# A change to a kernel

A Trainium2 kernel in Tile. Each change is traced through the code before it is run; then its result is given, and at the end why.

## The inputs

From the reference program:

~~~python
D_MODEL = 2048
BATCH = 1
SEQ = 256
DEPTH = 1
ATTN_WIDTH = D_MODEL // 2
HEAD_DIM = 64
N_DIFF_HEADS = ATTN_WIDTH // (2 * HEAD_DIM)
SSM_WIDTH = D_MODEL // 2
SSM_GROUP = 16
N_SSM_GROUPS = SSM_WIDTH // SSM_GROUP
SSM_STATE = 64
D_FF = -(-8 * D_MODEL // (3 * 256)) * 256
IN_COLS = 3 * ATTN_WIDTH + SSM_WIDTH + 2 * D_MODEL
Q_BLOCK = 128
EPS = 1e-6
DT_MIN = 1e-3
DT_MAX = 1e-1
NEG_INF = -1e30
kernel_name = "hybrid_diffattn_s5_gated_block"
_first_inputs = setup_inputs
_narrow_inputs = setup_inputs
~~~

The reference program's inputs, by name, type and shape:

~~~text
x: float32 [1, 256, 2048]
w_in: float32 [1, 2048, 8192]
lambda_q1: float32 [1, 64]
lambda_k1: float32 [1, 64]
lambda_q2: float32 [1, 64]
lambda_k2: float32 [1, 64]
subln_w: float32 [1, 128]
ssm_a_re: float32 [1, 64, 64]
ssm_a_im: float32 [1, 64, 64]
ssm_log_dt: float32 [1, 64]
ssm_b_re: float32 [1, 64, 64, 16]
ssm_b_im: float32 [1, 64, 64, 16]
ssm_c_re: float32 [1, 64, 16, 64]
ssm_c_im: float32 [1, 64, 16, 64]
ssm_d: float32 [1, 64, 16]
w_glu: float32 [1, 1024, 1024]
b_glu: float32 [1, 1024]
w_attn_branch: float32 [1, 1024, 2048]
w_ssm_branch: float32 [1, 1024, 2048]
w_out: float32 [1, 2048, 2048]
norm_mix_pre: float32 [1, 2048]
norm_mix_post: float32 [1, 2048]
w_ffn_gate: float32 [1, 2048, 5632]
w_ffn_up: float32 [1, 2048, 5632]
w_ffn_down: float32 [1, 5632, 2048]
norm_ffn_pre: float32 [1, 2048]
norm_ffn_post: float32 [1, 2048]
~~~

## The kernel

This version passes the check below. Parts that the changes do not touch are left out, as marked.

~~~python
import math
from contextlib import ExitStack
import concourse.bass as bass
import concourse.tile as tile
from concourse import mybir
from concourse.masks import make_identity
from concourse._compat import with_exitstack
F32 = mybir.dt.float32
F32R = mybir.dt.float32r
BF16 = mybir.dt.bfloat16
I32 = mybir.dt.int32
AF = mybir.ActivationFunctionType
ALU = mybir.AluOpType
AX = mybir.AxisListType
PSUM = bass.MemoryType.PSUM
P = 128
S = 256
DM = 2048
DFF = 5632
NH = 8
NG = 8
EPS = 1e-6
LAM_INIT = 0.8 - 0.6 * math.exp(0.0)
SIDE = 1.4
class InOrder:
    def __init__(self, tc, engine, pin):
        self.tc, self.engine, self.pin = tc, engine, pin
    def __getattr__(self, name):
        f = getattr(self.engine, name)
        def call(*a, **kw):
            ins = f(*a, **kw)
            return self.tc.keep_in_program_order(ins) if self.pin[0] else ins
        return call
class Block:
    def __init__(self, name, nk, load, lhs, evac, order=None, pre=None, post=None,
                 budget=0.0, alloc=None, mm=None, ensure=None, before=None):
        self.name, self.nk, self.load, self.lhs, self.evac = name, nk, load, lhs, evac
        self.order, self.pre, self.post, self.budget = order, pre, post, budget
        self.alloc, self.mm, self.ensure = alloc, mm, ensure
        self.before = before or {}
        self.sets, self.pairs = None, {}
def bank_order(nk, head=1, tail=2):
    steps = []
    banks = [(t, c) for t in range(2) for c in range(2)]
    if head:
        steps.append([(k, t, c) for t, c in banks for k in range(head)])
    for k in range(head, nk - tail):
        steps.append([(k, t, c) for t, c in banks])
    if tail:
        steps.append([(k, t, c) for t, c in banks for k in range(nk - tail, nk)])
    return steps
# ... lines 52 to 63 left out
        if tail:
            for c in range(2):
                steps.append([(k, t, c) for k in range(nk - tail, nk)])
    return steps
@with_exitstack
def hybrid_block_kernel(
    ctx: ExitStack,
    tc: tile.TileContext,
    x, w_in, lambda_q1, lambda_k1, lambda_q2, lambda_k2, subln_w,
    ssm_a_re, ssm_a_im, ssm_log_dt, ssm_b_re, ssm_b_im, ssm_c_re, ssm_c_im, ssm_d,
    w_glu, b_glu, w_attn_branch, w_ssm_branch, w_out, norm_mix_pre, norm_mix_post,
    w_ffn_gate, w_ffn_up, w_ffn_down, norm_ffn_pre, norm_ffn_post, out,
):
    nc = tc.nc
    pin = [True]
    V, A, T = (InOrder(tc, e, pin) for e in (nc.vector, nc.scalar, nc.tensor))
    G = nc.gpsimd
    dram = ctx.enter_context(tc.tile_pool(name="dram", bufs=1, space=bass.MemoryType.DRAM))
    stack_u = dram.tile([NG, 2, 3, 32, 2, S], F32, name="stack_u")
    stack_b = dram.tile([NG, 2, 3, 32, 2, 2, P], F32, name="stack_b")
    x, out = x[0], out[0]
    w_in, w_glu, w_wa, w_ws, w_out = w_in[0], w_glu[0], w_attn_branch[0], w_ssm_branch[0], w_out[0]
    w_g, w_u, w_d = w_ffn_gate[0], w_ffn_up[0], w_ffn_down[0]
    const = ctx.enter_context(tc.tile_pool(name="const", bufs=1))
    tpool = ctx.enter_context(tc.tile_pool(name="tpool", bufs=2))
    b8 = ctx.enter_context(tc.tile_pool(name="b8", bufs=6))
    acc_pool = ctx.enter_context(tc.tile_pool(name="acc", bufs=4, space=PSUM))
    side_pool = ctx.enter_context(tc.tile_pool(name="side", bufs=2, space=PSUM))
    ring = ctx.enter_context(tc.tile_pool(name="ring", bufs=1))
    gap = ctx.enter_context(tc.tile_pool(name="gap", bufs=1))
    phase = ctx.enter_context(ExitStack())
    mixp = phase.enter_context(tc.tile_pool(name="mixp", bufs=1))
    late = {}
    uid = [0]
    def nm(s):
        uid[0] += 1
        return f"{s}_{uid[0]}"
    def side():
        return side_pool.tile([P, 512], F32, tag="side", name=nm("side"))
    def side2():
        return side_pool.tile([P, 2, 512], F32, tag="side2", name=nm("side2"), bufs=1)
    cyc = dict(n=0, t=None)
    def side4():
        cyc["n"] += 1
        if cyc["n"] % 4 == 3:
            cyc["t"] = side2()
        return side() if cyc["n"] % 4 in (1, 2) else cyc["t"][:, 1 if cyc["n"] % 4 == 0 else 0, :]
    def big8(dtype=F32, shape=(P, 2048)):
        return b8.tile(list(shape), dtype, tag="b8", name=nm("b8"))
    def small(shape, tag, dtype=F32, bufs=1, pool=None):
        return (pool or mixp).tile(list(shape), dtype, tag=tag, name=nm(tag), bufs=bufs)
    class Scratch:
        def __init__(self, pieces):
            self.t = pieces
            self.at = [0] * len(pieces)
            self.tags = {}
        def tile(self, shape, dtype=F32, tag=None, name=None, bufs=1):
            n = 1
            for d in shape[1:]:
                n *= d
            key = (tag, n)
            if tag is None or key not in self.tags:
                i = next(i for i, a in enumerate(self.at) if a + n <= self.t[i].shape[1])
                self.tags[key] = (i, self.at[i])
                self.at[i] += n
            i, a = self.tags[key]
            v = self.t[i][:shape[0], a:a + n]
            if len(shape) == 3:
                v = v.rearrange("p (a b) -> p a b", a=shape[1])
            return v
    ga = gap.tile([P, 2, 2, 1024], F32, name="ga")
    flat = []
    state = dict(loaded=0, split=0, cap=None, pair=False)
    sums = ga[:, 0].rearrange("p a b -> p (a b)")
    raws, his, los = {}, {}, {}
    def do_load(i):
        blk, k = flat[i]
        if blk.sets:
            kind, kk = blk.sets[k]
            if kind == "D":
                r = ring.tile([P, 1, 1024], F32, tag="raw", name=nm("raw"), bufs=4)
                blk.load(kk, r)
                raws[i] = r[:, 0, :]
            elif kk not in blk.pairs:
                pair = [ga[:, 1, a, :].unsqueeze(1) for a in range(2)]
                for a, r in enumerate(pair):
                    blk.load(kk + a, r)
                blk.pairs[kk] = [r[:, 0, :] for r in pair]
                state["pair"] = True
            return 1
        if late.get("ffn") and i % 8 in (4, 6) and (blk.name != "down" or k >= 8):
            r = big8(shape=(P, 2, 1024))
            blk.load(k, r)
            raws[i], raws[i + 1] = r[:, 0, :], r[:, 1, :]
            return 2
        r = ring.tile([P, 1, 1024], F32, tag="raw", name=nm("raw"), bufs=4)
        blk.load(k, r)
        raws[i] = r[:, 0, :]
        return 1
    def do_split(i):
        blk, k = flat[i]
        if late and i % 5 >= 3:
            h = late["pool"].tile([P, 1024], F32R, tag="hi", name=nm("hi"), bufs=2)
            l = late["pool"].tile([P, 1024], F32R, tag="lo", name=nm("lo"), bufs=2)
        else:
            h = ring.tile([P, 1024], F32R, tag="hi", name=nm("hi"), bufs=3)
            l = ring.tile([P, 1024], F32R, tag="lo", name=nm("lo"), bufs=3)
        if i == 0:
            first_split(h, l, raws.pop(0))
            his[i], los[i] = h, l
            return
        if blk.ensure:
            blk.ensure(k)
        if blk.sets and blk.sets[k][0] != "D":
            kind, kk = blk.sets[k]
            r1, r2 = blk.pairs[kk]
            raw = dict(R2=r2, B1=r1[:, 0:512], T13=sums[:, 0:1024], T24=sums[:, 1024:2048])[kind]
        else:
            raw = raws.pop(i)
        his[i], los[i] = h, l
        h, l = h[:, 0:raw.shape[1]], l[:, 0:raw.shape[1]]
        A.copy(h, raw)
        V.tensor_tensor(l, raw, h.bitcast(F32), op=ALU.subtract)
        if blk.sets and blk.sets[k][0] == "B1":
            do_sums()
            state["pair"] = False
    def do_sums():
        pair = ga[:, 1].rearrange("p a (c n) -> p a c n", c=2)
        b21, b22 = pair[:, 1, 0], pair[:, 1, 1]
        t1, t3, t2, t4 = (sums[:, 512 * n:512 * n + 512] for n in range(4))
        V.tensor_tensor(sums[:, 0:1024].rearrange("p (a n) -> p a n", a=2), pair[:, :, 1], pair[:, 0], op=ALU.subtract)
        V.tensor_tensor(t2, b22, t1, op=ALU.subtract)
        V.tensor_tensor(t4, b21, t2, op=ALU.subtract)
    def ensure(i):
        ahead = min(i + (4 if late else 2 if i else 1), len(flat) - 1)
        hi_i = ahead if state["cap"] is None else min(ahead, state["cap"])
        last = min(ahead + (8 if late.get("ffn") else 4), len(flat) - 1)
        def loads():
            while state["loaded"] <= last:
                blk, k = flat[state["loaded"]]
                if blk.sets and blk.sets[k][0] == "R2" and state["pair"]:
                    break
                state["loaded"] += do_load(state["loaded"])
        loads()
        while state["split"] <= hi_i:
            do_split(state["split"])
            state["split"] += 1
            loads()
    def cap(blk, n, start=False):
        state["cap"] = None if n is None else blk.base + n
        if start:
            pin[0] = True
    def unpin():
        pin[0] = False
    tasks = []
    def pump(budget):
        was, pin[0] = pin[0], False
        while budget > 0 and tasks:
            try:
                r = next(tasks[0][1])
                if r == "switch":
                    tasks.append(tasks.pop(0))
                else:
                    budget -= r
            except StopIteration:
                tasks.pop(0)
        pin[0] = was
        return budget
    carry = [0.0]
    def drain(name):
        while any(n == name for n, _ in tasks):
            try:
                if next(tasks[0][1]) == "switch":
                    tasks.append(tasks.pop(0))
            except StopIteration:
                tasks.pop(0)
    def run_block(blk, base):
        if blk.pre:
            blk.pre()
        accs = blk.alloc() if blk.alloc else {
            (t, c): acc_pool.tile([P, 512], F32, tag="acc", name=nm("acc"))
            for t in range(2) for c in range(2)}
        seen = {}
        total = {}
        for st in blk.order:
            for m in st:
                key = blk.akey(m) if hasattr(blk, "akey") else (m[1], m[2])
                total[key] = total.get(key, 0) + 1
        queued = []
        for n_st, st in enumerate(blk.order):
            if n_st in blk.before:
                blk.before[n_st]()
            ensure(base + max(m[0] for m in st))
            for m in st:
                k, t, c = m
                key = blk.akey(m) if hasattr(blk, "akey") else (t, c)
                n = seen.get(key, 0)
                seen[key] = n + 1
                first, last = n == 0, n + 1 == total[key]
                h, l = his[base + k], los[base + k]
                if base == 0 and k < 3:
                    queued.append((accs[key], blk.lhs(k, t), h, l, slice(c * 512, c * 512 + 512), first, k))
                elif blk.mm:
                    blk.mm(m, accs, h, l, first, last)
                else:
                    xh, xl = blk.lhs(k, t)
                    ps = accs[key]
                    cs = slice(c * 512, c * 512 + 512)
                    T.matmul(ps, xh, h[:, cs], start=first, stop=False)
                    T.matmul(ps, xh, l[:, cs], start=False, stop=False)
                    T.matmul(ps, xl, h[:, cs], start=False, stop=last)
                if last:
                    blk.evac(key, accs)
            queued.sort(key=lambda q: (q[6], q[4].start))
            for n in range(3):
                for ps, x2, h, l, cs, first, _ in queued:
                    T.matmul(ps, x2[n // 2], (l if n == 1 else h)[:, cs], start=first and n == 0, stop=False)
            if base == 0 and st[0][0] == 1:
                pin[0] = False
            queued.clear()
            carry[0] += blk.budget * len(st) / 4.0
# ... lines 285 to 290 left out
    def load_std(w, col):
        def f(k, r):
            nc.sync.dma_start(
                r, w[k * P:(k + r.shape[1]) * P, col:col + 1024].rearrange("(a p) c -> p a c", p=P))
        return f
    ident = const.tile([P, P], F32, name="ident")
    make_identity(nc, ident)
    identb = const.tile([P, P], BF16, name="identb")
    maskb = const.tile([P, P], BF16, name="maskb")
    half = const.tile([P, 4], F32, name="half")
    V.memset(half, -0.5)
    def transpose(dst, src, rows=P):
        T.transpose(dst, src, ident[:rows, :rows])
    xT_h = tpool.tile([P, 16, S], F32R, tag="T16", name="xT_h")
    xT_l = tpool.tile([P, 16, S], F32R, tag="T16", name="xT_l")
    xn = [big8(), big8()]
    wrow = const.tile([16, P], F32, name="wrow")
    A.dma_start(wrow, norm_mix_pre[0].rearrange("(a p) -> a p", p=P))
    prow = const.tile([96, P], F32, name="prow")
# ... lines 310 to 318 left out
    def load_x(cb):
        for t in range(2):
            nc.sync.dma_start(xn[t][:, cb * 512:cb * 512 + 512],
                              x[t * P:(t + 1) * P, cb * 512:cb * 512 + 512])
    def load_x0(cc):
        for t in range(2):
            nc.sync.dma_start(xn[t][:, cc:cc + 256], x[t * P:(t + 1) * P, cc:cc + 256])
    load_x0(0)
    A.activation(const.tile([P, 1], F32, name="pretab"), half[:, :1], AF.Identity)
    warm = big8(BF16, (P, P))
    V.memset(warm, 0.0)
    def warm_up(n):
        for _ in range(n):
            T.matmul(wps[:, :P], warm, warm, start=True, stop=True)
    wps = side()
    warm_up(20)
    wmix = const.tile([P, 16], F32, name="wmix")
# ... lines 336 to 338 left out
    par = const.tile([P, 96], F32, name="par")
    wffn, bglu, dT, are, aim = (par[:, a:b] for a, b in ((0, 16), (16, 24), (24, 32), (32, 64), (64, 96)))
    ssx = const.tile([P, 2, 4], F32, name="ssx")
    def x_transposes(kk):
        ps = side4()
        for j in range(2):
            for t in range(2):
                k = 2 * kk + j
                transpose(ps[:, j * S + t * P:j * S + t * P + P], xn[t][:, k * P:(k + 1) * P])
        return ps
    def x_hi(k, ps):
        c = k % 2 * S
        A.activation(xT_h[:, k, :], ps[:, c:c + S], AF.Identity, scale=wmix[:, k:k + 1])
    def x_lo(k, ps):
        c = k % 2 * S
        V.scalar_tensor_tensor(xT_l[:, k, :], ps[:, c:c + S], wmix[:, k:k + 1],
                               xT_h[:, k, :].bitcast(F32), op0=ALU.mult, op1=ALU.subtract)
    def x_piece(kk):
        ps = x_transposes(kk)
        for k in (2 * kk, 2 * kk + 1):
            x_hi(k, ps)
            x_lo(k, ps)
    def make_rstd(ss, n, tag, inv):
        ms = const.tile([P, n], F32, name=nm(tag + "m"))
        V.tensor_scalar(ms, ss, inv, EPS, op0=ALU.mult, op1=ALU.add)
        r = const.tile([P, n], F32, name=nm(tag))
        G.tensor_tensor(r, ms, half[:, :n], op=ALU.pow)
        return r
    hold = {}
    def x_norm(i):
        if 0 <= i < 8:
            t, cb = i % 2, i // 2
            tc.keep_in_program_order(A.activation(
                small([P, 512], "prob", bufs=2), xn[t][:, cb * 512:cb * 512 + 512], AF.Square,
                accum_out=ssx[:, t, cb:cb + 1]))
        if i == 7:
            tot = const.tile([P, 2], F32, name="ssxt")
            V.tensor_reduce(tot, ssx, axis=AX.X, op=ALU.add)
            hold["rstd"] = make_rstd(tot, 2, "rstdx", 1.0 / DM)
    def dve_exp(dst, src, n, pool):
        M = 12582912.0 + 127.0
        t = {k: pool.tile([P, n], F32, tag=f"ex{k}", name=nm("ex")) for k in "xkrp"}
# ... lines 381 to 390 left out
    def dve_sincos(s_out, c_out, th, n, pool):
        M = 12582912.0
        t = {k: pool.tile([P, n], F32, tag=f"sc{k}", name=nm("sc")) for k in "qnzsca"}
# ... lines 394 to 398 left out
        def trunc(v, bits):
            f = struct.unpack("<I", struct.pack("<f", v))[0]
            f &= ~((1 << (24 - bits)) - 1)
            return struct.unpack("<f", struct.pack("<I", f))[0]
# ... lines 403 to 435 left out
    def prep():
# ... lines 437 to 440 left out
        fl = lambda t_: t_.rearrange("p a b -> p (a b)")
        pp = Scratch([ga.rearrange("p a b c -> p (a b c)"), fl(small([P, 4, S], "sre")), fl(small([P, 4, S], "sim"))])
        braw = [big8(shape=(32, 2048)) for _ in range(2)]
        for ap, r, n in rows:
            G.dma_start(prow[r:r + n, :], ap)
        for t_, ap in zip(braw, (ssm_b_re, ssm_b_im)):
            G.dma_start(t_, ap[0].rearrange("(a g) p h -> a (g p h)", g=2))
        cn = [mixp.tile([P, NG, 64], F32, name=nm("cn")) for _ in range(2)]
        for t_, ap in zip(cn, (ssm_c_re, ssm_c_im)):
            G.dma_start(t_, ap[0].rearrange("(a g) h p -> (g h) a p", g=8))
        ldt = pp.tile([32, 2], F32, name="ldt")
        G.dma_start(ldt, ssm_log_dt[0].rearrange("(a g) -> a g", g=2))
        lamv = pp.tile([P, 4, 64], F32, name="lamv")
        for j, ap in enumerate((lambda_q1, lambda_k1, lambda_q2, lambda_k2)):
            G.dma_start(lamv[:, j, :], ap.broadcast_to([P, 64]))
        subw = const.tile([P, P], F32, name="subw")
# ... lines 457 to 461 left out
        ldx = pp.tile([32, 2, 64], F32, name="ldx")
        V.tensor_copy(ldx, ldt.unsqueeze(2).broadcast_to([32, 2, 64]))
        ps = side()
        transpose(ps[:, :32], ldx.rearrange("a g p -> a (g p)"), 32)
        e_in = pp.tile([P, 34], F32, name="e_in")
        V.tensor_copy(e_in[:, 0:32], ps[:, :32])
        lm = pp.tile([P, 2, 64], F32, name="lm")
        V.tensor_tensor(lm, lamv[:, 0:4:2, :], lamv[:, 1:4:2, :], op=ALU.mult)
        V.tensor_reduce(e_in[:, 32:34], lm, axis=AX.X, op=ALU.add)
        e1 = pp.tile([P, 34], F32, name="e1")
        dve_exp(e1, e_in, 34, pp)
        yield 2.0
        nlam = const.tile([P, 1], F32, name="nlam")
# ... lines 475 to 480 left out
        adt = pp.tile([P, 32], F32, name="adt")
        V.tensor_tensor(adt, are, dt, op=ALU.mult)
        rr = mixp.tile([P, 32], F32, name="rr")
# ... lines 484 to 486 left out
        th = pp.tile([P, 8, 32], F32, name="th")
# ... lines 488 to 491 left out
        sn = pp.tile([P, 8, 32], F32, name="sn")
        cs = pp.tile([P, 8, 32], F32, name="cs")
        fl = lambda t_: t_.rearrange("p a b -> p (a b)")
        yield from dve_sincos(fl(sn), fl(cs), fl(th), 256, pp)
        w = [pp.tile([P, 32], F32, name=nm("cw")) for _ in range(6)]
# ... lines 497 to 521 left out
        bb = [mixp.tile([P, 32, 16], F32, name=nm("bb")) for _ in range(2)]
        bc = lambda c_: c_.unsqueeze(1).broadcast_to([P, 16, 32])
        tmp = [pp.tile([P, 16, 32], F32, name=nm("bt")) for _ in range(2)]
        for o, (c0, c1, op) in enumerate(((cre, cim, ALU.subtract), (cim, cre, ALU.add))):
            V.tensor_tensor(tmp[0], bps[0], bc(c0), op=ALU.mult)
            V.tensor_tensor(tmp[1], bps[1], bc(c1), op=ALU.mult)
# ... lines 528 to 530 left out
        for base, levels in ((0, 4), (4, 3)):
            c_ = mixp.tile([P, 32, 1 << levels], F32, name=nm("tabc"))
            s_ = mixp.tile([P, 32, 1 << levels], F32, name=nm("tabs"))
# ... lines 534 to 539 left out
            t1 = pp.tile([P, 32, 8], F32, tag="tt1", name=nm("tt1"))
            t2 = pp.tile([P, 32, 8], F32, tag="tt2", name=nm("tt2"))
            for l in range(levels):
                n = 1 << l
                pc = cs[:, base + l, :].unsqueeze(2).broadcast_to([P, 32, n])
                ps_ = sn[:, base + l, :].unsqueeze(2).broadcast_to([P, 32, n])
                G.tensor_tensor(t1[:, :, :n], c_[:, :, :n], pc, op=ALU.mult)
                G.tensor_tensor(t2[:, :, :n], s_[:, :, :n], ps_, op=ALU.mult)
# ... lines 548 to 553 left out
        hold.update(bb=bb, tabs=tabs, cn=cn)
        blkB, blkC = [], []
        for i in range(2):
            blkB.append([mixp.tile([P, 4, 32], F32, name=nm("blkB")) for _ in range(2)])
            blkC.append([mixp.tile([P, 4, 32], F32, name=nm("blkC")) for _ in range(2)])
            for t_ in blkB[i] + blkC[i]:
                G.memset(t_, 0.0)
        hold.update(blkC=blkC)
        yield 0.1
        bh, bl = (ga[:, i, :, :].rearrange("p a (c o q) -> p (a c) o q", c=4, o=2) for i in range(2))
        for gg in range(NG // 2):
            ps = side()
# ... lines 566 to 576 left out
            yield 0.7
        for n, t_ in enumerate((bh, bh, bl)):
            for j in range(4):
                nc.sync.dma_start(stack_b[:, j // 2, n, :, j % 2].rearrange("g q o n -> q g o n"), t_[32 * j:32 * j + 32])
                yield 0.2
    def table(hh):
# ... lines 583 to 587 left out
        up = lambda t_: t_[:, :, P:S].rearrange("p j (a b) -> p j a b", b=16)
        lo = lambda t_: t_[:, sl, :].unsqueeze(2).broadcast_to([P, 2, 8, 16])
        hi = lambda t_: t_[:, sl, :].unsqueeze(3).broadcast_to([P, 2, 8, 16])
        G.tensor_tensor(up(tcs), hi(ca), lo(cb), op=ALU.mult)
        G.tensor_tensor(t2, hi(sa), lo(sb), op=ALU.mult)
# ... lines 593 to 597 left out
    def mirror(tcs, tss):
        A.copy(tcs[:, :, 0:P], tcs[:, :, S - 1:P - 1:-1])
        A.mul(tss[:, :, 0:P], tss[:, :, S - 1:P - 1:-1], -1.0)
    def u_parts():
        un = hold["u"]
        uT = big8(shape=(P, 8, S))
        hold["yT"] = uT
        uh, ul = big8(shape=(P, 8, S)), big8(shape=(P, 8, S))
        for kk in range(4):
            ps = side()
            for j in range(2):
                for t in range(2):
                    k = 2 * kk + j
                    transpose(ps[:, j * S + t * P:j * S + t * P + P],
                              un[:, t * 1024 + k * P:t * 1024 + (k + 1) * P])
            ks = slice(2 * kk, 2 * kk + 2)
            fl = lambda t_: t_[:, ks, :].rearrange("p a b -> p (a b)")
            A.copy(fl(uT), ps)
            A.copy(fl(uh).bitcast(F32R), ps)
            V.tensor_tensor(fl(ul), ps, fl(uh), op=ALU.subtract)
            yield 0.6
        for n, t_ in enumerate((uh, ul, uh)):
            for j in range(4):
                nc.sync.dma_start(stack_u[:, j // 2, n, :, j % 2].rearrange("g q n -> q g n"), t_[32 * j:32 * j + 32])
                yield 0.3
    def ssm():
# ... lines 624 to 626 left out
        def finish(g, bC, sre, sim):
            yp = side()
            for o, st in enumerate((sre, sim)):
                for j in range(4):
                    T.matmul(yp[32 * j:32 * j + 32, :S], bC[o][:, j, :], st[:, j, :],
                             start=(o == 0), stop=(o == 1), skip_group_check=True)
            V.scalar_tensor_tensor(uT[:, g, :], uT[:, g, :], dT[:, g:g + 1], yp[:, :S],
                                   op0=ALU.mult, op1=ALU.add)
        def group(g):
            cn, bC = hold["cn"], hold["blkC"][g % 2]
            ps = side()
            for o in range(2):
                cd = small([P, 2, 64], "cdup")
                A.copy(cd, cn[o][:, g, :].unsqueeze(1).broadcast_to([P, 2, 64]))
                transpose(ps[:, o * P:(o + 1) * P], cd.rearrange("p a b -> p (a b)"))
            for o in range(2):
# ... lines 643 to 648 left out
        def fetch(hh):
            g, hf = hh // 2, hh % 2
            got = []
            for st, tag in ((stack_u, "us"), (stack_b, "bs")):
                raw = small([96, 2, S], tag + "f", bufs=1)
                nc.sync.dma_start(raw, st[g, hf].rearrange("s q j n -> (s q) j n" if tag == "us" else "s q j o n -> (s q) j (o n)"))
                t_ = small([96, 2, S], tag, F32R)
                A.copy(t_, raw)
                got.append(t_)
            hold["stack"] = got
        def bu_mm(hf):
            us, bs = hold.pop("stack")
            bu = side2()
            for o in range(2):
                for jj in range(2):
                    T.matmul(bu[:, jj, o * S:(o + 1) * S], bs[:, jj, o * P:(o + 1) * P], us[:, jj, :],
                             start=(o == 0), stop=True, skip_group_check=True)
            return bu
        pend = None
# ... lines 668 to 672 left out
        for hh in range(2 * NG):
# ... lines 674 to 678 left out
            if hh + 1 < 2 * NG:
                nxt = table(hh + 1)
            if hf == 1 and g + 1 < NG:
                yield from group(g + 1)
            tA, tB, tC, tD = (small([P, 2, S], "ss" + n) for n in "ABCD")
# ... lines 684 to 724 left out
        finish(*pend)
        y1h, y1l = big8(F32R, (P, 8, S)), big8(F32R, (P, 8, S))
        hold["y1"] = (y1h, y1l)
        yield 0.4
# ... lines 729 to 731 left out
        tc.keep_in_program_order(A.activation(const.tile([P, 1], F32, name="presig"), half[:, :1], AF.Sigmoid))
# ... lines 733 to 736 left out
    def attn():
        q, k, v = hold["q"], hold["k"], hold["v"]
        yh = big8(F32R, (P, 8, S))
        yl = big8(F32R, (P, 8, S))
        hold["ya"] = (yh, yl)
        live = {}
        def s_qk(h):
            ps = side()
            for i, src in enumerate((q, k)):
                for t in range(2):
                    transpose(ps[:, i * S + t * P:i * S + t * P + P],
                              src[:, t * 1024 + h * P:t * 1024 + (h + 1) * P])
            qk = small([P, 2, S], "qk")
            A.copy(qk.rearrange("p a b -> p (a b)"), ps)
            live["qk", h] = qk
            yield 0.1
        off = (0, 256)
        def s_soft(h):
# ... lines 755 to 757 left out
            for t in range(2):
                n = (t + 1) * P
                for c in range(2):
                    cr = slice(64 * c, 64 * c + 64)
                    T.matmul(sc[t][:, c, :], qk[cr, 0, t * P:(t + 1) * P], qk[cr, 1, 0:n],
                             start=(t == 0), stop=False, skip_group_check=True)
            for t in range(2):
                for c in range(2):
                    T.matmul(sc[t][:, c, t * P:t * P + P], identb, maskb,
                             start=False, stop=(t == 1), skip_group_check=True)
            mx = small([P, 2, 2], "mx", bufs=2)
            for t in range(2):
# ... lines 770 to 784 left out
        def s_a(h):
            p_, sm = live["p", h], live.pop(("sm", h))
            rs = small([P, 2, 2], "rs", bufs=2)
            V.reciprocal(rs, sm)
            V.tensor_tensor(rs[:, :, 1], rs[:, :, 1], hold["nlam"].broadcast_to([P, 2]), op=ALU.mult)
            for t in range(2):
                n = (t + 1) * P
                p0, p1 = (p_[:, off[t] + c * n:off[t] + (c + 1) * n] for c in range(2))
                A.activation(p1, p1, AF.Copy, scale=rs[:, t, 1:2])
                V.scalar_tensor_tensor(p0, p0, rs[:, t, 0:1], p1, op0=ALU.mult, op1=ALU.add)
            yield 0.9
        def s_at(h):
            p_ = live.pop(("p", h))
            ps = side()
            for i, (t, kt) in enumerate(((0, 0), (1, 0), (1, 1))):
                transpose(ps[:, i * P:(i + 1) * P], p_[:, off[t] + kt * P:off[t] + (kt + 1) * P])
            aT = small([P, 384], "aT", bufs=2)
            A.copy(aT, ps[:, :384])
            live["aT", h] = aT
            yield 0.1
        def s_pv(h):
            aT = live.pop(("aT", h))
            ps = side()
            vv = lambda kt: v[:, kt * 1024 + h * P:kt * 1024 + (h + 1) * P]
            T.matmul(ps[:, 0:P], aT[:, 0:P], vv(0), start=True, stop=False, skip_group_check=True)
            T.matmul(ps[:, P:2 * P], aT[:, P:2 * P], vv(0), start=False, stop=False, skip_group_check=True)
            T.matmul(ps[:, P:2 * P], aT[:, 2 * P:3 * P], vv(1), start=False, stop=True, skip_group_check=True)
            ss = small([P, 2], "oss", bufs=2)
            o = small([P, 2, P], "o", bufs=2)
# ... lines 814 to 822 left out
        def s_o(h):
            o, ro = live["o", h]
            for t in range(2):
                V.scalar_tensor_tensor(o[:, t, :], o[:, t, :], ro[:, t:t + 1], hold["subw"],
                                       op0=ALU.mult, op1=ALU.mult)
            yield 0.4
        def s_out(h):
            o, _ = live.pop(("o", h))
            ps = side()
            for t in range(2):
                transpose(ps[:, t * P:(t + 1) * P], o[:, t, :])
            A.copy(yh[:, h, :], ps[:, :S])
            V.tensor_tensor(yl[:, h, :], ps[:, :S], yh[:, h, :].bitcast(F32), op=ALU.subtract)
            yield 0.4
# ... lines 837 to 841 left out
    def lhs_of(th, tl):
        def f(k, t):
            return th[:, k, t * P:(t + 1) * P], tl[:, k, t * P:(t + 1) * P]
        return f
    eng = [0]
    def scaled_copy(dst, src, sc):
        eng[0] += 1
        if eng[0] % 4:
            A.activation(dst, src, AF.Copy, scale=sc)
        else:
            V.tensor_scalar(dst, src, sc, None, op0=ALU.mult)
    def proj_evac(name):
        def f(key, accs):
            t, c = key
            if name not in hold:
                hold[name] = big8()
            scaled_copy(hold[name][:, t * 1024 + c * 512:t * 1024 + c * 512 + 512], accs[key],
                        hold["rstd"][:, t:t + 1])
        return f
    lx = lhs_of(xT_h, xT_l)
    blocks = []
    def add(*a, **kw):
        b = Block(*a, **kw)
        if b.order is None:
            b.order = bank_order(b.nk)
        blocks.append(b)
        return b
    def first_split(h, l, raw):
        ps = x_transposes(0)
        warm_up(8)
        lo, hi = slice(0, 512), slice(512, 1024)
        V.tensor_copy(h[:, lo], raw[:, lo])
        x_hi(0, ps)
        A.copy(h[:, hi], raw[:, hi])
        for cs in (lo, hi):
            V.tensor_tensor(l[:, cs], raw[:, cs], h[:, cs].bitcast(F32), op=ALU.subtract)
        x_lo(0, ps)
        x_hi(1, ps)
        x_lo(1, ps)
    xdone = [1]
    def x_ensure(k):
        while xdone[0] <= min(k // 2, 7):
            x_piece(xdone[0])
            xdone[0] += 1
        x_norm(k - 8)
    def first_load(k, r):
        if k == 0:
            for c in (0, 512):
                nc.sync.dma_start(r[:, 0, c:c + 512], w_in[0:P, 3072 + c:3584 + c])
            load_x0(256)
            return
        load_std(w_in, 3072)(k, r)
        if k in (1, 3, 6):
            load_x((1, 3, 6).index(k) + 1)
    tasks.append(("prep", prep()))
    add("ssm", 16, first_load, lx, proj_evac("u"), budget=1.2, ensure=x_ensure)
    def post_u():
        tasks.insert(0, ("u", u_parts()))
        tasks.append(("s5", ssm()))
# ... lines 901 to 904 left out
    def post_v():
        tasks.append(("attn", attn()))
        hold["switch"] = True
    blocks[-1].post = post_v
    def ga_evac(half_):
        def f(key, accs):
            t, c = key
            scaled_copy(ga[:, t, half_, c * 512:c * 512 + 512], accs[key], hold["rstd"][:, t:t + 1])
        return f
    for hf in range(2):
        add(f"ga{hf}", 16, load_std(w_in, 4096 + 1024 * hf), lx, ga_evac(hf), budget=SIDE)
    def wa_pre():
        drain("attn")
        for t in range(2):
            for hf in range(2):
                A.activation(ga[:, t, hf, :], ga[:, t, hf, :], AF.Sigmoid)
    def lya(k, t):
        yh, yl = hold["ya"]
        return yh[:, k, t * P:(t + 1) * P], yl[:, k, t * P:(t + 1) * P]
    def wa_evac(hf):
        def f(key, accs):
            t, c = key
            d = ga[:, t, hf, c * 512:c * 512 + 512]
            V.tensor_tensor(d, accs[key], d, op=ALU.mult)
        return f
# ... lines 930 to 932 left out
    def gs_evac(half_):
        def f(key, accs):
            t, c = key
            if ("gs", half_) not in hold:
                hold[("gs", half_)] = big8()
            scaled_copy(hold[("gs", half_)][:, t * 1024 + c * 512:t * 1024 + c * 512 + 512], accs[key],
                        hold["rstd"][:, t:t + 1])
        return f
    for hf in range(2):
        add(f"gs{hf}", 16, load_std(w_in, 6144 + 1024 * hf), lx, gs_evac(hf), budget=SIDE)
    def gs_sigmoid(hf):
        for c in (0, 1024):
            g = hold[("gs", hf)][:, c:c + 1024]
            A.activation(g, g, AF.Sigmoid)
    def glu_pre():
        drain("s5")
        phase.close()
        late["pool"] = phase.enter_context(tc.tile_pool(name="late", bufs=1))
        hold["hT"] = late["pool"].tile([P, 44, S], F32, name="hT")
        hold["y2"] = (big8(F32R, (P, 8, S)), big8(F32R, (P, 8, S)))
    def glu_alloc():
        return [acc_pool.tile([P, 512], F32, tag="acc", name=nm("acc")) for _ in range(4)]
    def glu_mm(m, accs, h, l, first, last):
        k, mt, _ = m
        y1h, y1l = hold["y1"]
        ps = accs[mt // 2][:, (mt % 2) * S:(mt % 2) * S + S]
        ws = slice(mt * P, (mt + 1) * P)
        T.matmul(ps, h[:, ws], y1h[:, k, :], start=(first and mt % 2 == 0), stop=False, skip_group_check=True)
        T.matmul(ps, h[:, ws], y1l[:, k, :], start=False, stop=False, skip_group_check=True)
        T.matmul(ps, l[:, ws], y1h[:, k, :], start=False, stop=last, skip_group_check=True)
    def glu_evac(key, accs):
        mt = key[0]
        if mt % 2 == 0:
            return
        ks = slice(mt - 1, mt + 1)
        sg = hold["hT"][:, ks, :]
        for m in (0, 1):
            A.activation(sg[:, m, :], accs[mt // 2][:, m * S:m * S + S], AF.Sigmoid,
# ... lines 971 to 975 left out
    add("glu", 8, load_std(w_glu, 0), None, glu_evac, mm=glu_mm, alloc=glu_alloc, pre=glu_pre,
        order=[[(k, mt, 0) for mt in range(8)] for k in range(6)]
        + [[(k, mt, 0) for mt in (2 * b, 2 * b + 1) for k in (6, 7)] for b in range(4)], budget=0.6,
        before={2: lambda: gs_sigmoid(0), 4: lambda: gs_sigmoid(1), 6: lambda: cap(glu, 10, True)})
    glu = blocks[-1]
    def ly2(k, t):
        yh, yl = hold["y2"]
        return yh[:, k, t * P:(t + 1) * P], yl[:, k, t * P:(t + 1) * P]
    def ws_evac(hf):
        def f(key, accs):
            t, c = key
            g = hold[("gs", hf)][:, t * 1024 + c * 512:t * 1024 + c * 512 + 512]
            d = ga[:, t, hf, c * 512:c * 512 + 512]
            V.tensor_tensor(g, accs[key], g, op=ALU.mult)
            V.tensor_tensor(d, d, g, op=ALU.add)
        return f
    mT = {}
    def m_transpose(hf):
        if not mT:
            mT["h"] = tpool.tile([P, 16, S], F32R, tag="T16", name="mT_h")
            mT["l"] = tpool.tile([P, 16, S], F32R, tag="T16", name="mT_l")
        for kk in range(4):
            ps = side4()
            for j in range(2):
                for t in range(2):
                    cc = (2 * kk + j) * P
                    transpose(ps[:, j * S + t * P:j * S + t * P + P], ga[:, t, hf, cc:cc + P])
            k0 = hf * 8 + 2 * kk
            A.copy(mT["h"][:, k0:k0 + 2, :].rearrange("p a b -> p (a b)"), ps)
            V.tensor_tensor(mT["l"][:, k0:k0 + 2, :].rearrange("p a b -> p (a b)"), ps,
# ... lines 1006 to 1008 left out
    def ws_post(hf):
        def f():
            tasks.append((f"mt{hf}", m_transpose(hf)))
        return f
# ... lines 1013 to 1015 left out
    def lm(k, t):
        return mT["h"][:, k, t * P:(t + 1) * P], mT["l"][:, k, t * P:(t + 1) * P]
    ssm_ = const.tile([P, 2, 4], F32, name="ssm_")
    ssh = const.tile([P, 2, 4], F32, name="ssh")
    hx = []
    wpost = []
    def wo_pre():
        drain("mt0")
        drain("mt1")
        w_ = big8()
        A.dma_start(w_, norm_mix_post.broadcast_to([P, DM]))
        wpost.append(w_)
        for t in range(2):
            h_ = big8()
            A.dma_start(h_, x[t * P:(t + 1) * P, :])
            hx.append(h_)
        hold["mix"] = [big8(), big8()]
        hold["sc"] = big8()
    def wo_square(key, accs, hf):
        t, c = key
        A.activation(hold["sc"][:, 1536:2048], accs[key], AF.Square, accum_out=ssm_[:, t, 2 * hf + c:2 * hf + c + 1])
    def wo_scale(key, accs, hf):
        t, c = key
        cs = slice(hf * 1024 + c * 512, hf * 1024 + c * 512 + 512)
        V.tensor_tensor(hold["mix"][t][:, cs], accs[key], wpost[0][:, cs], op=ALU.mult)
    def wo_evac(hf):
        def f(key, accs):
            if hf == 1 and key == (1, 1):
                def rest():
                    wo_scale((1, 0), accs, 1)
                    wo_square(key, accs, 1)
                    norm_h(1)
# ... lines 1048 to 1051 left out
            wo_square(key, accs, hf)
            if hf == 1 and key[1] == 1:
                norm_h(0)
            if (hf, key) != (1, (1, 0)):
                wo_scale(key, accs, hf)
            if hf == 1 and key[1] == 1:
                h_add(0, 0)
        return f
# ... lines 1060 to 1062 left out
    def norm_h(t):
        tot = const.tile([P, 1], F32, name=nm("mtot"))
        V.tensor_reduce(tot, ssm_[:, t, :], axis=AX.X, op=ALU.add)
        rm[t] = make_rstd(tot, 1, "rstdm", 1.0 / DM)
        if not zT:
            zT["h"] = tpool.tile([P, 16, S], F32R, tag="T16", name="zT_h")
            zT["l"] = tpool.tile([P, 16, S], F32R, tag="T16", name="zT_l")
    def h_add(t, cb):
        cs = slice(cb * 512, cb * 512 + 512)
        V.scalar_tensor_tensor(hx[t][:, cs], hold["mix"][t][:, cs], rm[t], hx[t][:, cs],
                               op0=ALU.mult, op1=ALU.add)
    def zf(t):
        return ga[:, t].rearrange("p a (k n) -> p (a k) n", n=P)
    def sums_of(k, i, n, part):
        if k == 10:
            return hold["cd"][part][:, (6, 7, 14, 15)[i]:(6, 7, 14, 15)[i] + n]
        return hold["cs"][part][:, i:i + n, k // 8]
    def combos(cb):
        if cb == 0:
            cs = big8(F32R, (P, 2, 4, 2, P))
            hold["cs"], hold["cd"] = (cs[:, 0], cs[:, 1]), [big8(F32R, (P, 16, P)) for _ in range(2)]
        z0, z1 = zf(0), zf(1)
        n = 2 if cb else 4
# ... lines 1086 to 1100 left out
    def h_transpose(t, cb):
        ps = side4()
        for j in range(4):
            k = 4 * cb + j
            transpose(ps[:, j * P:(j + 1) * P], hx[t][:, k * P:(k + 1) * P])
        z = zf(t)[:, 4 * cb:4 * cb + 4, :]
        V.tensor_tensor(z, ps.rearrange("p (a b) -> p a b", a=4),
                        wffn[:, 4 * cb:4 * cb + 4].unsqueeze(2).broadcast_to([P, 4, P]), op=ALU.mult)
        zs[t, cb] = z
    def h_split(t, cb, between=None):
        z = zs[t, cb]
        hi, lo = (zT[n][:, 4 * cb:4 * cb + 4, t * P:(t + 1) * P] for n in "hl")
        def split(a, b):
            A.copy(hi[:, a:b, :], z[:, a:b, :])
            V.tensor_tensor(lo[:, a:b, :], z[:, a:b, :], hi[:, a:b, :].bitcast(F32), op=ALU.subtract)
        if cb == 0:
            split(0, 1)
            if between:
                between()
            split(1, 4)
        else:
            split(0, 4)
    def h_piece(t, cb):
        h_transpose(t, cb)
        h_split(t, cb)
    def h_square(t, cb):
        tc.keep_in_program_order(A.activation(
            hold["sc"][:, 1536:2048], hx[t][:, cb * 512:cb * 512 + 512], AF.Square,
            accum_out=ssh[:, t, cb:cb + 1]))
    def norm2():
        tot = const.tile([P, 2], F32, name="ssht")
        V.tensor_reduce(tot, ssh, axis=AX.X, op=ALU.add)
        hold["rstd2"] = make_rstd(tot, 2, "rstdh", 1.0 / DM)
        late["ffn"] = True
    add("wo0", 16, load_std(w_out, 0), lm, wo_evac(0), budget=0.6, pre=wo_pre)
    add("wo1", 16, load_std(w_out, 1024), lm, wo_evac(1), budget=0.6,
        order=token_order(16, tail=3)[:-2] + [[(13, 1, 0), (13, 1, 1)], [(14, 1, 0), (15, 1, 0)],
                                              [(14, 1, 1), (15, 1, 1)]],
        before={12: lambda: cap(wo1, 17, True), 13: lambda: cap(wo1, 17, True), 16: lambda: cap(wo1, 18), 17: lambda: h_transpose(0, 0)})
    wo1 = blocks[-1]
    def lz(k, t):
        return zT["h"][:, k, t * P:(t + 1) * P], zT["l"][:, k, t * P:(t + 1) * P]
    def load_ffn(b):
        def f(k, r):
            for w, c0 in ((w_g, 0), (w_u, 512)):
                nc.sync.dma_start(r[:, :, c0:c0 + 512],
                                  w[k * P:(k + r.shape[1]) * P, b * 512:(b + 1) * 512].rearrange("(a p) c -> p a c", p=P))
        return f
    hid = {}
    wpost2 = []
    def ffn_evac(b):
        def f(key, accs):
            t, c = key
            if c == 0:
                return
            sg = hold["sc"][:, t * 512:t * 512 + 512]
            A.activation(sg, accs[(t, 0)], AF.Silu, scale=hold["rstd2"][:, t:t + 1])
            V.scalar_tensor_tensor(sg, accs[(t, 1)], hold["rstd2"][:, t:t + 1], sg,
                                   op0=ALU.mult, op1=ALU.mult)
            hid[(b, t)] = sg
            if t == 1:
                tasks.append((f"hid{b}", hid_t(b)))
        return f
    def hid_t(b):
        for t in range(2):
            ps = side()
            sg = hid.pop((b, t))
            for j in range(4):
                transpose(ps[:, j * P:(j + 1) * P], sg[:, j * P:(j + 1) * P])
            A.copy(hold["hT"][:, 4 * b:4 * b + 4, t * P:(t + 1) * P], ps.rearrange("p (j q) -> p j q", j=4))
            yield 0.5
    NB = DFF // 512
    add("ffn0", 16, load_ffn(0), lz, ffn_evac(0), budget=0.6)
    blocks[-1].order = token_order(16, head=4)[:8] + bank_order(16)[4:]
    ffn0 = blocks[-1]
    quad = lambda k: [(kind, k) for kind in ("R2", "B1", "T13", "T24")]
    plain = lambda *ks: [("D", k) for k in ks]
    SETS = (plain(0, 1, 2, 3) + quad(6) + plain(4, 5) + quad(10) + plain(8, 9) + quad(14)
            + plain(12, 13))
    USES = dict(D=(("P4", 0), ("P5", 1), ("P2", 0), ("P3", 1)), R2=(("P2", 0), ("P3", 1)), B1=(("P1", 0),),
                T13=(("P7", 1), ("P5", 0)), T24=(("P6", 0), ("P4", 1)))
    def s_mm(m, accs, h, l, first, last):
        n, key, c = m
        kind, k = SETS[n]
        (ch, cl), (dh, dl) = hold["cs"], hold["cd"]
        z = lambda k_, t: tuple(zT[i][:, k_, t * P:(t + 1) * P] for i in "hl")
        if kind == "D":
            xh, xl = dict(P4=z(k, 1), P5=z(k, 1), P2=z(k, 0), P3=(dh[:, k], dl[:, k]))[key]
        elif key in ("P1", "P2", "P4"):
            xh, xl = dict(P1=z(k, 0), P2=z(k + 1, 0), P4=z(k + 1, 1))[key]
        else:
            i = dict(P7=0, P5=1, P6=2, P3=3)[key]
            xh, xl = (sums_of(k, i, 1, part)[:, 0] for part in (0, 1))
        ps, sl = accs[key], slice(c * 512, c * 512 + 512)
        T.matmul(ps, xh, h[:, sl], start=first, stop=False)
        T.matmul(ps, xh, l[:, sl], start=False, stop=False)
        T.matmul(ps, xl, h[:, sl], start=False, stop=last)
    def s_alloc(b):
        def f():
            wide = side2()
            acc = lambda: acc_pool.tile([P, 512], F32, tag="acc", name=nm("acc"))
            d = {}
            if b % 2:
                for key in ("P4", "P5", "P2", "P3"):
                    d[key] = acc()
                d["P1"], d["P6"], d["P7"] = side(), wide[:, 0, :], wide[:, 1, :]
            else:
                d["P4"], d["P5"], d["P2"] = wide[:, 0, :], wide[:, 1, :], side()
                for key in ("P1", "P6", "P7", "P3"):
                    d[key] = acc()
            return d
        return f
    def s_evac(b):
        def f(key, accs):
            s0, s1, X, Y = (hold["sc"][:, 512 * n:512 * n + 512] for n in range(4))
            plus = lambda o, a, k_: V.tensor_tensor(o, a, accs[k_], op=ALU.add)
            def gated(t, g, u):
                A.activation(g, g, AF.Silu, scale=hold["rstd2"][:, t:t + 1])
                V.scalar_tensor_tensor(g, u, hold["rstd2"][:, t:t + 1], g, op0=ALU.mult, op1=ALU.mult)
                hid[(b, t)] = g
            if key == "P1":
                A.copy(s0, accs["P1"])
            elif key == "P6":
                plus(X, s0, "P6")
                plus(Y, X, "P7")
            elif key == "P4":
                plus(s1, Y, "P4")
            elif key == "P5":
                plus(X, X, "P5")
                plus(Y, Y, "P5")
                gated(1, s1, Y)
            elif key == "P2":
                plus(s0, s0, "P2")
            elif key == "P3":
                plus(X, X, "P3")
                gated(0, s0, X)
                tasks.append((f"hid{b}", hid_t(b)))
        return f
    every = [[(n, key, c) for key, c in USES[kind]] for n, (kind, _) in enumerate(SETS)]
    s_order = [st[:3] for st in every[:3]] + [[st[3] for st in every[:3]]] + every[3:-2]
    s_order.append([st[i] for i in range(4) for st in every[-2:]])
    for b in range(1, NB):
        add(f"ffn{b}", len(SETS), load_ffn(b), None, s_evac(b), budget=0.6, mm=s_mm, alloc=s_alloc(b), order=s_order)
        blocks[-1].sets = SETS
        blocks[-1].akey = lambda m: m[1]
    def steps(*fs):
        def f():
            for g, *a in fs:
                g(*a)
        return f
    ffn0.before = {
        0: steps((cap, wo1, 19)), 3: steps((h_piece, 1, 0)),
        4: steps((cap, wo1, 20), (h_add, 0, 1)),
# ... lines 1254 to 1265 left out
    def down_ensure(ci):
        if ci % 2:
            return
        k = ci // 2
        hh = small([P, S], "hTh", F32R, bufs=3, pool=late["pool"])
        hl = small([P, S], "hTl", F32R, bufs=3, pool=late["pool"])
        A.copy(hh, hold["hT"][:, k, :])
        V.tensor_tensor(hl, hold["hT"][:, k, :], hh.bitcast(F32), op=ALU.subtract)
        hs[k] = (hh, hl)
    def ldn(ci, t):
        hh, hl = hs[ci // 2]
        return hh[:, t * P:(t + 1) * P], hl[:, t * P:(t + 1) * P]
    def load_dn(ci, r):
        k, c0, n = ci // 2, ci % 2 * 1024, r.shape[1]
        nc.sync.dma_start(r.rearrange("p a c -> p (a c)"), w_d[k * P:(k + 1) * P, c0:c0 + 1024 * n])
    def dn_alloc():
        d = {}
        wide = side2()
        for t in range(2):
            for c in range(4):
                if c < 2:
                    d[(t, c)] = acc_pool.tile([P, 512], F32, tag="acc", name=nm("acc"))
                else:
                    d[(t, c)] = side() if t == 1 else wide[:, c - 2, :]
        return d
    ssf = const.tile([P, 2, 4], F32, name="ssf")
    def dn_evac(key, accs):
        t, c = key
        if key == (0, 0):
            hold["f"] = [tpool.tile([P, DM], F32, tag="T16", name=nm("f")) for _ in range(2)]
            pin[0] = True
        if key == (0, 2):
            return
# ... lines 1299 to 1301 left out
        if c == 3:
            tot = const.tile([P, 1], F32, name=nm("ftot"))
# ... lines 1304 to 1317 left out
    def dn_finish(t, c0, n, eng=None):
        f, r, cs = hold["f"][t], hold["rf", t], slice(c0, c0 + n)
        if eng:
            A.activation(f[:, cs], f[:, cs], AF.Copy, scale=r)
            eng.tensor_tensor(hx[t][:, cs], f[:, cs], hx[t][:, cs], op=ALU.add)
        else:
            V.scalar_tensor_tensor(hx[t][:, cs], f[:, cs], r, hx[t][:, cs], op0=ALU.mult, op1=ALU.add)
        nc.sync.dma_start(out[t * P:(t + 1) * P, cs], hx[t][:, cs])
# ... lines 1326 to 1333 left out
    def dn_pre():
        for b in range(NB):
            drain(f"hid{b}")
    def dn_weights():
        w_ = big8()
        A.dma_start(w_, norm_ffn_post.broadcast_to([P, DM]))
        wpost2.append(w_)
# ... lines 1341 to 1349 left out
_INS = ['x', 'w_in', 'lambda_q1', 'lambda_k1', 'lambda_q2', 'lambda_k2', 'subln_w',
# ... lines 1351 to 1353 left out
_OUTS = [((1, 256, 2048), 'float32')]
def kernel(**inputs):
# ... lines 1356 to 1359 left out
    from concourse.bass_utils import run_bass_kernel_spmd as _run
    nc = _bacc.Bacc("TRN2", target_bir_lowering=False, num_devices=1)
    arrays, args = {}, []
    for name in _INS:
        a = _np.ascontiguousarray(inputs[name])
        arrays[f"in_{name}_dram"] = a
        args.append(nc.dram_tensor(f"in_{name}_dram", a.shape, _mybir.dt.from_np(a.dtype), kind="ExternalInput").ap())
    for i, (shape, dtype) in enumerate(_OUTS):
        dt = _mybir.dt.from_np(_np.dtype(dtype))
        args.append(nc.dram_tensor(f"out_{i}_dram", shape, dt, kind="ExternalOutput").ap())
    with _tile.TileContext(nc, schedule_with_timeline_sim=True) as tc:
        hybrid_block_kernel(tc, *args)
    r = _run(nc, [arrays], core_ids=[0])
# ... lines 1373 to 1375 left out
~~~

## The check

Each version is built for the chip and then run in the instruction-level simulator with its race detector on. The run must end, and the outputs must be finite and agree with the reference within bounds. A version can fail by a data race, a semaphore race, a deadlock, NaN or inf, wrong values, a read of memory that it has not written, or a refusal by the build. The simulator fills memory that was never written with NaN and refuses most reads of bytes that still belong to an earlier tile. Tile gives a tile its slot at its first write; tiles of one tag take their slots in the order in which the code first writes them, while other ready work may be reordered; a deadlock over slots is found when the kernel is built.

## Change 1, to the kernel above

~~~diff
--- before.py
+++ after.py
@@ -136,6 +136,8 @@
     state = dict(loaded=0, split=0, cap=None, pair=False)
     sums = ga[:, 0].rearrange("p a b -> p (a b)")
     raws, his, los = {}, {}, {}
+    def own(blk, k):
+        return k == 10 and blk.name != f"ffn{NB - 1}"
     def do_load(i):
         blk, k = flat[i]
         if blk.sets:
@@ -145,11 +147,11 @@
                 blk.load(kk, r)
                 raws[i] = r[:, 0, :]
             elif kk not in blk.pairs:
-                pair = [ga[:, 1, a, :].unsqueeze(1) for a in range(2)]
-                for a, r in enumerate(pair):
-                    blk.load(kk + a, r)
-                blk.pairs[kk] = [r[:, 0, :] for r in pair]
-                state["pair"] = True
+                both = hold["hT"][:, 36:44].rearrange("p (a k) s -> p a (k s)", a=2) if own(blk, kk) else ga[:, 1]
+                for a in range(2):
+                    blk.load(kk + a, both[:, a, :].unsqueeze(1))
+                blk.pairs[kk] = (both[:, 0, :], both[:, 1, :], both)
+                state["pair"] = state["pair"] or not own(blk, kk)
             return 1
         if late.get("ffn") and i % 8 in (4, 6) and (blk.name != "down" or k >= 8):
             r = big8(shape=(P, 2, 1024))
@@ -176,7 +178,7 @@
             blk.ensure(k)
         if blk.sets and blk.sets[k][0] != "D":
             kind, kk = blk.sets[k]
-            r1, r2 = blk.pairs[kk]
+            r1, r2, both = blk.pairs[kk]
             raw = dict(R2=r2, B1=r1[:, 0:512], T13=sums[:, 0:1024], T24=sums[:, 1024:2048])[kind]
         else:
             raw = raws.pop(i)
@@ -185,10 +187,10 @@
         A.copy(h, raw)
         V.tensor_tensor(l, raw, h.bitcast(F32), op=ALU.subtract)
         if blk.sets and blk.sets[k][0] == "B1":
-            do_sums()
-            state["pair"] = False
-    def do_sums():
-        pair = ga[:, 1].rearrange("p a (c n) -> p a c n", c=2)
+            do_sums(both)
+            state["pair"] = state["pair"] and own(blk, kk)
+    def do_sums(both):
+        pair = both.rearrange("p a (c n) -> p a c n", c=2)
         b21, b22 = pair[:, 1, 0], pair[:, 1, 1]
         t1, t3, t2, t4 = (sums[:, 512 * n:512 * n + 512] for n in range(4))
         V.tensor_tensor(sums[:, 0:1024].rearrange("p (a n) -> p a n", a=2), pair[:, :, 1], pair[:, 0], op=ALU.subtract)
@@ -201,7 +203,7 @@
         def loads():
             while state["loaded"] <= last:
                 blk, k = flat[state["loaded"]]
-                if blk.sets and blk.sets[k][0] == "R2" and state["pair"]:
+                if blk.sets and blk.sets[k][0] == "R2" and state["pair"] and not own(blk, blk.sets[k][1]):
                     break
                 state["loaded"] += do_load(state["loaded"])
         loads()
@@ -1175,7 +1177,7 @@
     ffn0 = blocks[-1]
     quad = lambda k: [(kind, k) for kind in ("R2", "B1", "T13", "T24")]
     plain = lambda *ks: [("D", k) for k in ks]
-    SETS = (plain(0, 1, 2, 3) + quad(6) + plain(4, 5) + quad(10) + plain(8, 9) + quad(14)
+    SETS = (plain(0, 1, 2) + quad(6) + plain(3, 4, 5) + quad(10) + plain(8, 9) + quad(14)
             + plain(12, 13))
     USES = dict(D=(("P4", 0), ("P5", 1), ("P2", 0), ("P3", 1)), R2=(("P2", 0), ("P3", 1)), B1=(("P1", 0),),
                 T13=(("P7", 1), ("P5", 0)), T24=(("P6", 0), ("P4", 1)))
~~~

### Trace

1. Hunks in order.
   - `own(blk, k)`: true for k == 10 in every set block except `ffn10` (`NB` = 5632 // 512 = 11).
   - `do_load`: the k = 10 pair goes to `hold["hT"][:, 36:44]`, viewed as [P, 2, 1024]. Other pairs stay in `ga[:, 1]`. `blk.pairs` becomes a 3-tuple, and `state["pair"]` is raised only for `ga`.
   - `do_split`: unpacks three values, passes `both` to `do_sums`, and clears the flag unless the quad is owned.
   - `do_sums(both)`: reads the given buffer and still writes `sums` in `ga[:, 0]`.
   - `loads`: an owned R2 skips the gate.
   - `SETS`: D3 moves from position 3 to position 7. Quad 6 moves from 4..7 to 3..6.

2. Names. `own`, `do_load` and `do_split` are closures that run when blocks run. `hold["hT"]` is made in `glu_pre`, and `NB` is bound before the ffn blocks are added. In `do_split`, `both` and `kk` are bound whenever the kind is not "D", and B1 is such a kind. No unbound name results.

3. Shapes. `hT` is [P, 44, 256] F32. Rows 36:44 hold 8 × 256 = 2048 floats; "p (a k) s -> p a (k s)" with a=2 gives two contiguous runs of 1024. `both[:, a, :].unsqueeze(1)` is [P, 1, 1024], so `load_ffn` writes columns 0..511 and 512..1023 from one 128-row block. For `ga[:, 1]` the view is likewise [P, 2, 1024]. `do_sums` splits it to [P, 2, 2, 512], so b21 and b22 are the same pieces as before. The DMA is HBM to SBUF on all 128 partitions, without a cast, and the Vector and Scalar reads are SBUF F32. No new tile is allocated.

4. Does a live hidden value sit in `hT[:, 36:44]` while it serves as scratch? `hid_t(b)` writes `4 * b:4 * b + 4`: b = 8 reaches 32..35, b = 9 writes 36..39 and b = 10 writes 40..43. `hid9` is queued at P3 of `ffn9`, after that block's positions 10..13 were split. `ffn10` is not an owner, so it writes no scratch over `hid9`. GLU uses only rows 0..7 of `hT`. Thus `A.copy(hold["hT"][:, 4 * b:4 * b + 4, ...` comes last in code order, with its WAR wait on the split and sum reads generated by Tile. Every byte read by `down_ensure` comes from `hid_t`.

5. Can one owner overwrite the previous owner's pair too early? A block has 3+4+3+4+2+4+2 = 22 sets, as before. Load look-ahead is 4 + 8 = 12. The pair at position 10 of block b+1 is 22 after its predecessor, so it is loaded when the current position is at least 20; the old B1 at position 11 was split long before. The reads precede the new DMA in code order.

6. The `ga` gate, by hand for `ffn1`.
   - R2(6) at position 3 sets `pair` True. Position 4 is B1(6): `pair` becomes `pair and False`.
   - R2(10) is owned and leaves it False. R2(14) at position 16 loads when `i` reaches 4 and sets it True.
   - B1(10) at position 11 keeps True through `own(blk, kk)`. B1(14) at 17 clears it.
   - Next block, R2(6) at 25 is requested when i is 13; with the flag up, `break` holds it until B1(14) is split at i = 13 (17 = 13 + 4). The following `loads()` resumes.
   - `ffn10`: R2(10) loads in `ga` after B1(6), and B1(10) clears for R2(14).
   No set is split before its load.

7. Does an early load of quad 14 hurt `sums`? The load touches `ga[:, 1]`; only `do_sums` writes `ga[:, 0]`. T13 and T24 of quad 10 (positions 12, 13) split before B1(14) at 17. The two halves are disjoint.

8. Accumulator order after the move. `s_order` takes `every[:3]` (still D0, D1, D2), then their P3 uses, then `every[3:-2]`, which now begins at R2(6). First writes by key remain P4, P5, P2, P3, P1, P7, P6. At the end P1 finishes at 17, P7 at 18, P6 at 19, and the final list finishes P4, P5, P2, P3. `elif key == "P6"` reads P7 after its last matmul. Each product owns a bank, so each one's `first` clears only its own bits. D3's four products keep index 3 of the data and simply arrive at position 7.

9. Split slots. At step 2 of a block the splits run to position 6, while set 0 is still used by the P3 step. Five hi/lo pairs exist, so split 5 waits for set 0's P3 matmuls. Of the splits those need only 0..2, and they need the P3 bank, whose earlier owner was evacuated in code written earlier. ACT waiting there does not hold what PE needs, so no cycle forms. In the raw ring, D loads keep index order, and for its slot each waits for an earlier split.

10. `ffn0` to `ffn1`. Does the earlier position of quad 6 put its load before a reader of the normalised values in `ga[:, 1]`? `zf(t)` is `ga[:, t]`, written by `h_transpose` and read by `h_split` and `combos`. The load was requested at flat `ffn0.base` + 20 and is now at + 19. With `late["ffn"]` set that is k = 7 instead of 8; without it k = 11 instead of 12, that is, step 15 instead of 16, since `bank_order(16)[4:]` puts k = 4 at step 8. So it moves one step earlier if `norm2` runs before step 12 or from step 16 on, and stays put if it runs at 12..15. A `combos` placed on that one step would read weights in place of z. The schedule lies in lines 1254 to 1265, left out. Printed lines show no reader on that step, so this is a suspicion left open.

11. First `do_sums` over `zf(0)`: position 4 of `ffn1`, split at i = base + 0, after all of `ffn0`'s steps. R2(6)'s P3 operand `sums_of(6, 3, ...)` is used at `ffn1` step 4, after the D sets' `dh` reads from the same `combos` family. Nothing printed places its writer later.

12. Weighing. The riskiest new access is the DMA into `hT[:, 36:44]`; it closes by `blk.name != f"ffn{NB - 1}"` together with `hid_t`'s row range. The one open place is step 10, which would give finite wrong values, and no printed line establishes it. The forecast is that the version should pass, with F as the likeliest failure.

Verdict before the run: it passes the check (chance of passing: 69 in 100).

### Result

The version passed the check.

## Why change 1 passed

A near version deadlocked:

~~~text
DeadlockException: Deadlock detected!
Tile b8_1214_6383 (needed by I-6384, InstDMACopy from kernel.py::1146) is waiting for a slot of tag 'b8' of pool 'b8' (bufs=6); all of that tag's slots are held by b8_1042_5353, b8_1043_5355, b8_1046_5359, b8_1187_6181, b8_1188_6182, b8_1189_6183.
Tile hTh_1876_10018 (needed by I-10020, InstTensorCopy from kernel.py::31) is waiting for a slot of tag 'hTh' of pool 'late' (bufs=3); all of that tag's slots are held by hTh_1845_9884, hTh_1852_9912, hTh_1868_9978.
[cut]
~~~

From that version to this one:

~~~diff
--- before.py
+++ after.py
@@ -137,4 +137,6 @@
     sums = ga[:, 0].rearrange("p a b -> p (a b)")
     raws, his, los = {}, {}, {}
+    def own(blk, k):
+        return k == 10 and blk.name != f"ffn{NB - 1}"
     def do_load(i):
         blk, k = flat[i]
@@ -146,9 +148,9 @@
                 raws[i] = r[:, 0, :]
             elif kk not in blk.pairs:
-                both = big8(shape=(P, 2, 1024)) if kk == 10 else ga[:, 1]
+                both = hold["hT"][:, 36:44].rearrange("p (a k) s -> p a (k s)", a=2) if own(blk, kk) else ga[:, 1]
                 for a in range(2):
                     blk.load(kk + a, both[:, a, :].unsqueeze(1))
                 blk.pairs[kk] = (both[:, 0, :], both[:, 1, :], both)
-                state["pair"] = state["pair"] or kk != 10
+                state["pair"] = state["pair"] or not own(blk, kk)
             return 1
         if late.get("ffn") and i % 8 in (4, 6) and (blk.name != "down" or k >= 8):
@@ -187,5 +189,5 @@
         if blk.sets and blk.sets[k][0] == "B1":
             do_sums(both)
-            state["pair"] = state["pair"] and kk == 10
+            state["pair"] = state["pair"] and own(blk, kk)
     def do_sums(both):
         pair = both.rearrange("p a (c n) -> p a c n", c=2)
@@ -202,5 +204,5 @@
             while state["loaded"] <= last:
                 blk, k = flat[state["loaded"]]
-                if blk.sets and blk.sets[k][0] == "R2" and state["pair"] and blk.sets[k][1] != 10:
+                if blk.sets and blk.sets[k][0] == "R2" and state["pair"] and not own(blk, blk.sets[k][1]):
                     break
                 state["loaded"] += do_load(state["loaded"])
~~~

The easiest break was the storage of the second pair. The near version took it from `big8`, a six-slot tag. Its message says `b8_1214_6383`, written by an `InstDMACopy`, waits while six tiles hold every slot. By name order these are likely the two `hx` tiles and `hold["sc"]` (1042, 1043, 1046, the `wo_pre` allocations) and `cs` with the two `cd` (1187 to 1189, from `combos`). `s_mm` reads `cs` and `cd` in every set block up to `ffn10`, `s_evac` uses `hold["sc"]`, and `dn_finish` uses `hx`. So no slot frees until work that itself needs the waiting load. The `hTh` wait is likely downstream.

The passing version writes `hold["hT"][:, 36:44]`, already allocated, so no slot is asked for. Those rows are idle until `hid9` fills 36..39 and `hid10` fills 40..43. `blk.name != f"ffn{NB - 1}"` keeps `ffn10`, whose pair would overlap `hid9`, in `ga[:, 1]`; dropping that condition is not run. In `ffn9` the pair is read at positions 10 and 11, before `hid9` is queued at P3. That a slot is freed only after all accessors of its tile is Tile's release rule; the message itself shows only which tiles hold the slots.

On a chip. No chip run of this version is shown, and a pass in the simulator leaves that open.

The trace in hindsight. Step 4 decided it, with step 3's "No new tile is allocated". Two statements are false.
- Step 6, "leaves it False": R2(10)'s load needs i of at least −2 (10 − 12), which the step order first meets at i = −1, and the flag is then True, raised earlier by R2(6) (at i = −9 if `late["ffn"]` is set by then); B1(6) clears it at i = 0. The conclusion stands.
- Step 7, "only `do_sums` writes `ga[:, 0]`": `h_transpose` also writes it through `zf(0)`, in the earlier phase.

Step 10 rested on left-out hook lines; the pass settles, for this run, that the load, whether or not it moved one step earlier, spoiled no values. Step 11 rested partly on the left-out part of `combos`.

To carry over. When a change moves scratch data from one place to another, check that the place either needs no slot or has one free while the older tiles stay live, and check which later block writes the reused rows before their last scratch read.
